# A change to a kernel

A Trainium2 kernel in raw Bass. Each change is traced through the code before it is run; then its result is given, and at the end why.

## The inputs

From the reference program:

~~~python
D_MODEL = 2048
BATCH = 1
SEQ = 256
DEPTH = 2
DEC_BATCH = 8
DEC_SEQ = 8
PAST_LEN = 2048
PAGE_SIZE = 128
N_MIXERS = 2
N_CONV_LAYERS = (DEPTH + 1) // 2
N_MLSTM_LAYERS = DEPTH // 2
CONV_WIDTH = 31
CONV_STATE = CONV_WIDTH - 1
N_HEADS = 8
DV_HEAD = D_MODEL // N_HEADS
DQK_HEAD = DV_HEAD // 2
CHUNK = 64
D_FF = -(-8 * D_MODEL // (3 * 256)) * 256
RMS_EPS = 1e-6
LN_EPS = 1e-5
kernel_name = 'hybrid_conformer_conv_mlstm_decoder_step'
_drawn_inputs = setup_inputs
def setup_inputs(seed: int = 0) -> dict:
    key = jax.random.key(seed)
    ks = iter(jax.random.split(key, 40))
    def nrm(shape, scale):
        return scale * jax.random.normal(next(ks), shape, jnp.float32)
    D = D_MODEL
    NC, NM = N_CONV_LAYERS, N_MLSTM_LAYERS
    HK = N_HEADS * DQK_HEAD
    HV = N_HEADS * DV_HEAD
    return {
        'x_prompt': nrm((BATCH, SEQ, D), 1.0),
        'x_sample': nrm((DEC_BATCH, DEC_SEQ, D), 1.0),
        'cache_conv': nrm((NC, DEC_BATCH, CONV_STATE, D), 0.5),
        'state_C': nrm((NM, DEC_BATCH, N_HEADS, DQK_HEAD, DV_HEAD), 0.3),
        'state_n': nrm((NM, DEC_BATCH, N_HEADS, DQK_HEAD), 0.3),
        'state_m': nrm((NM, DEC_BATCH, N_HEADS), 0.5),
        'conv_w_pw1': nrm((NC, D, 2 * D), D ** -0.5),
        'conv_b_pw1': nrm((NC, 2 * D), 0.02),
        'conv_w_dw': nrm((NC, CONV_WIDTH, D), CONV_WIDTH ** -0.5),
        'conv_b_dw': nrm((NC, D), 0.02),
        'conv_ln_g': 1.0 + nrm((NC, D), 0.05),
        'conv_ln_b': nrm((NC, D), 0.02),
        'conv_w_pw2': nrm((NC, D, D), D ** -0.5),
        'conv_b_pw2': nrm((NC, D), 0.02),
        'mlstm_w_q': nrm((NM, D, HK), D ** -0.5),
        'mlstm_w_k': nrm((NM, D, HK), D ** -0.5),
        'mlstm_w_v': nrm((NM, D, HV), D ** -0.5),
        'mlstm_w_o': nrm((NM, D, HV), D ** -0.5),
        'mlstm_w_i': nrm((NM, D, N_HEADS), D ** -0.5),
        'mlstm_b_i': -3.0 + nrm((NM, N_HEADS), 0.1),
        'mlstm_w_f': nrm((NM, D, N_HEADS), D ** -0.5),
        'mlstm_b_f': 3.0 + nrm((NM, N_HEADS), 0.1),
        'mlstm_g_norm': 1.0 + nrm((NM, HV), 0.05),
        'mlstm_w_out': nrm((NM, HV, D), HV ** -0.5),
        'ffn_w_gate': nrm((DEPTH, D, D_FF), D ** -0.5),
        'ffn_w_up': nrm((DEPTH, D, D_FF), D ** -0.5),
        'ffn_w_down': nrm((DEPTH, D_FF, D), D_FF ** -0.5),
        'norm_mix_pre': 1.0 + nrm((DEPTH, D), 0.05),
        'norm_mix_post': 1.0 + nrm((DEPTH, D), 0.05),
        'norm_ffn_pre': 1.0 + nrm((DEPTH, D), 0.05),
        'norm_ffn_post': 1.0 + nrm((DEPTH, D), 0.05),
    }
def setup_inputs(seed=0):
    import zlib
    import numpy as np
    out = dict(_drawn_inputs(seed))
    spreads = {}
    factors = {}
    for name, (base, spread) in spreads.items():
        noise = np.random.default_rng([zlib.crc32(name.encode()), seed]).standard_normal(out[name].shape)
        drawn = base * np.exp(spread * noise) if base else spread * noise
        out[name] = __import__('jax').numpy.asarray(drawn.astype(out[name].dtype))
    for name, factor in factors.items():
        out[name] = (out[name] * factor).astype(out[name].dtype)
    return out
~~~

## The kernel

This version passes the check below. Parts that the changes do not touch are left out, as marked.

~~~python
from contextlib import ExitStack
import concourse.bass as bass
from concourse import mybir
ALU = mybir.AluOpType
ACT = mybir.ActivationFunctionType
F32 = mybir.dt.float32
F32R = mybir.dt.float32r
P = 128
BIG = -1.0e30
AHEAD = 3
SLOTS = 4
BANKS = 4
# ... lines 13 to 41 left out
):
    _, TP, D = x_prompt.shape
    B, L, _ = x_sample.shape
    TS = B * L
    T = TP + TS
    C = D // P
    _, _, H, DK, DV = state_C.shape
    W = conv_w_dw.shape[1]
    TAIL = W - 1
    DFF = ffn_w_gate.shape[2]
    FC = DFF // P
    assert DK == P and DV == 2 * P and TP == 2 * P and TS <= 64 and C == 2 * H
# ... lines 54 to 73 left out
    with ctx:
        def sem(name):
            return ctx.enter_context(nc.semaphore(name))
        at = [(nc.sbuf_base + 63) // 64 * 64]
        def sb(name, shape, dt=F32, place=None):
            size = 4
            for n in shape[1:]:
                size *= n
            where = at[0] if place is None else place[0]
            nxt = (where + size + 31) // 32 * 32
            if place is None:
                at[0] = nxt
            else:
                place[0] = nxt
            return nc.alloc_sbuf_tensor_at(name, list(shape), dt, offset=where)
# ... lines 89 to 92 left out
        xg = sb("xg", [P, C, T], place=[at[0] - 2 * C * T * 4])
        assert at[0] % 32 == 0 and (C * T * 4) % 32 == 0
        branch_at = [at[0]]
# ... lines 96 to 101 left out
        diags_a = sb("diags_a", [P, 16, P], place=[hi_at + SLOTS * 1024 * 2])
        diags_b = sb("diags_b", [P, 16, P], place=[lo_at + SLOTS * 1024 * 2])
# ... lines 104 to 111 left out
        ones = sb("ones", [P, P])
# ... lines 113 to 123 left out
        acc2 = sb("acc2", [P, 2, T], place=[at[0] - 2 * T * 4])
# ... lines 125 to 132 left out
        mask_s = sb("mask_s", [TS, TS])
        seg = sb("seg", [TS, B])
        assert at[0] <= nc.sbuf_usable_end, at[0]
        here = [shared_at]
        u_smp = sb("u_smp", [P, C, B, TAIL + L], place=here)
        u_rows_at = here[0]
        cache_rows = sb("cache_rows", [B // 2 * TAIL, 2, D], place=here)
        u_spare = [u_rows_at]
        u_rows = sb("u_rows", [TS + TAIL, D], place=u_spare)
        u_new = sb("u_new", [P, C, TS + TAIL], place=u_spare)
        assert u_spare[0] <= here[0]
        u_prm_at = here[0]
        u_prm = sb("u_prm", [P, C, TAIL + TP], place=here)
        x_rows2 = sb("x_rows2", [TS, D], place=[u_prm_at])
        assert here[0] <= shared_end
        x_rows = sb("x_rows", [P, 2, D], place=[branch_at[0]])
        wdw_rows = sb("wdw_rows", [P, 4, P], place=here)
        assert here[0] <= shared_end
        spare = [xl_at]
        pair = lambda name, *shape: sb(name, [P, *shape], place=spare)
        WIN, LANES, WSLOTS = TAIL + L, TP // L + B, 3
        u_win = pair("u_win", WSLOTS, WIN * LANES)
        assert spare[0] <= xl_at + C * T * 4
        xg0 = sb("xg0", [P, C, T], place=[xl_at])
        assert here[0] <= shared_end
        here = [shared_at]
        cell = lambda name, shape: sb(name, shape, place=here)
        hn = cell("hn", [P, C, T])
        qT = cell("qT", [P, T])
        kT = cell("kT", [P, T])
        vT = cell("vT", [P, 2, T])
# ... lines 164 to 171 stand in the diff
        qw_seq = cell("qw_seq", [P, B, TS])
        inter = cell("inter", [2 * TS, DV])
        qn = cell("qn", [P, TS])
        g_state = cell("g_state", [P, B])
        hq = cell("hq", [P, 2, T])
        Cn_prm = cell("Cn_prm", [P, DV + B + 1])
        c_tok = cell("c_tok", [P, 3, H])
        gr_tok = cell("gr_tok", [P, 3, H])
# ... lines 180 to 186 stand in the diff
            row(n) for n in ("i_row", "f_row", "f_abs", "f_min", "b_row", "c_row",
                             "keep_row", "cut_row", "gr_row", "cum_row"))
        m_row = sb("m_row", [H, T], place=[tB_at])
        assert here[0] <= shared_at + C * T * 4
        here = [shared_at]
        y_rows = sb("y_rows", [P, 3, D], place=here)
        PS = ctx.enter_context(nc.psum_tensor("PS", [P, 8, 512], F32))
        v_at = {}
        vec_dmas = []
        for k, (name, ap) in enumerate((("mix_pre", norm_mix_pre), ("mix_post", norm_mix_post),
                                        ("ffn_pre", norm_ffn_pre), ("ffn_post", norm_ffn_post))):
            for l in range(2):
                v_at[f"{name}{l}"] = 2 * C * k + C * l
            vec_dmas.append((2 * C * k, 2 * C, 0, ap.rearrange("l (c p) -> (l c) p", p=P)))
        r0 = 0
        for name, ap, n in (("b_pw1", conv_b_pw1, 2 * C), ("b_dw", conv_b_dw, C), ("ln_g", conv_ln_g, C),
                            ("ln_b", conv_ln_b, C), ("b_pw2", conv_b_pw2, C), ("g_mh", mlstm_g_norm, C)):
            v_at[name] = P + r0
            vec_dmas.append((r0, n, 1, ap.rearrange("l (c p) -> (l c) p", p=P)))
            r0 += n
        vec_rows = [P, r0]
        v_at["w_dw"] = 2 * P
        def vec(name, c, n=1):
            return vcol[:, bass.ds(c + v_at[name], n)]
        raw_in = [sem(f"raw_in{s}") for s in range(SLOTS)]
        hi_done, lo_done, units_used = sem("hi_done"), sem("lo_done"), sem("units_used")
        bank_done = sem("bank_done")
        banks_read = sem("banks_read")
        x_in = [sem("x_in0"), sem("x_in1")]
        vec_in, wdw_in, cache_in, gates_in, C0_in = (sem(n) for n in ("vec_in", "wdw_in", "cache_in", "gates_in", "C0_in"))
        consts_ready, vec_turned, vec_ready = sem("consts_ready"), sem("vec_turned"), sem("vec_ready")
        x_even, x_normed = sem("x_even"), sem("x_normed")
        x_turned, cache_turned, cache_ready = sem("x_turned"), sem("cache_turned"), sem("cache_ready")
        prep_scaled, prep_front, prep_act = sem("prep_scaled"), sem("prep_front"), sem("prep_act")
        prep_sq, prep_hi, prep_lo, prep_sum = sem("prep_sq"), sem("prep_hi"), sem("prep_lo"), sem("prep_sum")
        pair_sum = sem("pair_sum")
        stat_sum, stat_root, stat_inv, ln_step = sem("stat_sum"), sem("stat_root"), sem("stat_inv"), sem("ln_step")
        sums_clear = sem("sums_clear")
        br_out, br_sq, br_acc = sem("br_out"), sem("br_sq"), sem("br_acc")
        up_gate, up_silu, up_prod, up_hi, h_ready = (sem(n) for n in ("up_gate", "up_silu", "up_prod", "up_hi", "h_ready"))
        glu_in, glu_sig, u_laid, conv_step, conv_sq, conv_sum = (
            sem(n) for n in ("glu_in", "glu_sig", "u_laid", "conv_step", "conv_sq", "conv_sum"))
        diag_ready, tail_u, tail_mm, tail_step, tail_out = (
            sem(n) for n in ("diag_ready", "tail_u", "tail_mm", "tail_step", "tail_out"))
        first_front, first_hi = sem("first_front"), sem("first_hi")
        mean_sum, mean_sq = sem("mean_sum"), sem("mean_sq")
        u_packed, u_turned, u_copied, u_out = sem("u_packed"), sem("u_turned"), sem("u_copied"), sem("u_out")
        gate_mm, row_dve, row_act, row_turned, row_cols, n0_turned = (
# ... lines 235 to 241 stand in the diff
        inter_done, inter_ready = sem("inter_done"), sem("inter_ready")
        hq_ready, hq_sq, hq_sum, hq_ln, hq_rs, hn_ready = (
            sem(n) for n in ("hq_ready", "hq_sq", "hq_sum", "hq_ln", "hq_rs", "hn_ready"))
        Cp_done, Cp_read, Cs_done, C_new, n_scaled, n_done = (
            sem(n) for n in ("Cp_done", "Cp_read", "Cs_done", "C_new", "n_scaled", "n_done"))
        o_gate = sem("o_gate")
        C_out, Cp_out, m_out, n_turned, n_copied, y_turned, y_copied, y_out, stored = (
            sem(n) for n in ("C_out", "Cp_out", "m_out", "n_turned", "n_copied", "y_turned", "y_copied", "y_out", "stored"))
        CACHE_TURNS = {3: [0], 4: [1, 2], 5: [3, 4], 6: [5, 6], 7: [7]}
        def landed(phase, k, s):
            return phase.landed0 + 16 * phase.dmas * (k + 1)
        def bank_of(group):
            return (group % 2) * BANKS
        def wait_bank(eng, p, g, m):
            if m < BANKS - 1:
                eng.wait_ge(bank_done, g * 3 + (3 * p.group0 + m + 1))
            else:
                eng.wait_ge(units_used, g * p.units + (p.unit0 + p.units))
        def conv_done(c):
            return (c // 2) * (2 * W) + (2 * W + 1 if c % 2 else 2 * W + 1 - LATE)
        def tap_order():
# ... lines 263 to 269 left out
        def tail_weights(j, slot):
            quads = raw[:, slot, :, :].rearrange("p k (r n) -> p (k r) n", r=2)
            w = conv_w_pw1[0].rearrange("(k p) n -> p k n", p=P)[:, 4 * (j % 4):4 * (j % 4) + 4, :]
            col = (C - 2 + j // 4) * P
            yield quads[:, :, 0:P], w[:, :, col:col + P]
            yield quads[:, :, P:2 * P], w[:, :, D + col:D + col + P]
# ... lines 276 to 279 left out
        def weight_dmas(p, g, j, slot):
            pair = lambda ap: ap.rearrange("(k p) n -> p k n", p=P)
            rows2 = lambda w, first: pair(w)[:, first:first + 2, :]
            half = BANKS // 2 * P
            if p.name == "pw1":
                w = rows2(conv_w_pw1[0], 2 * j)
                yield raw[:, slot, :, 0:half], w[:, :, bass.ds(g * half, half)]
                yield raw[:, slot, :, half:2 * half], w[:, :, bass.ds(g * half + D, half)]
            elif p.name[:2] == "up":
                l, s0 = int(p.name[2]), seg_of[p.name[3]] * P
                yield raw[:, slot, :, 0:half], rows2(ffn_w_gate[l], 2 * j)[:, :, bass.ds(g * half + s0, half)]
                yield raw[:, slot, :, half:2 * half], rows2(ffn_w_up[l], 2 * j)[:, :, bass.ds(g * half + s0, half)]
            elif p.name == "qkv":
                yield raw[:, slot, :, 0:P], rows2(mlstm_w_q[0], 2 * j)[:, :, bass.ds(g * P, P)]
                yield raw[:, slot, :, P:2 * P], rows2(mlstm_w_k[0], 2 * j)[:, :, bass.ds(g * P, P)]
                yield raw[:, slot, :, 2 * P:4 * P], rows2(mlstm_w_v[0], 2 * j)[:, :, bass.ds(g * DV, DV)]
# ... lines 296 to 307 left out
        def _(sp):
# ... lines 309 to 313 left out
            def load(p, g, j, k_in_phase, n):
                slot = j % SLOTS if p.units % SLOTS == 0 else k_in_phase % SLOTS
                if p is ph["pw1"] or isinstance(n, int) and n < UNSPLIT + SLOTS:
# ... lines 317 to 344 left out
        def _(pool):
# ... lines 346 to 350 left out
            g.memset(ones[:, :], 1.0).then_inc(consts_ready, 1)
# ... lines 352 to 375 left out
            g.memset(mask_s[:, :], 0.0)
# ... lines 377 to 380 left out
            g.affine_select(out=mask_s[:, :], in_=mask_s[:, :], compare_op=ALU.is_ge, fill=BIG, base=0,
# ... lines 382 to 385 left out
            g.affine_select(out=mask_s[:, :], in_=mask_s[:, :], compare_op=ALU.is_ge, fill=BIG, base=0,
                            pattern=[[-L, B], [0, L]], channel_multiplier=1)
            last = g.affine_select(out=seg[:, :], in_=seg[:, :], compare_op=ALU.is_ge, fill=0.0, base=L - 1,
                                   pattern=[[L, B]], channel_multiplier=-1)
            last.then_inc(masks_ready, 1)
            pool.wait_ge(masks_ready, 3)
            g.tensor_copy(fold[0:TS, :], ident[0:TS, 0:TS]).then_inc(fold_ready, 1)
            pool.wait_ge(fold_ready, 1)
            g.tensor_copy(fold[TS:2 * TS, :], ident[TS:2 * TS, TS:2 * TS]).then_inc(fold_ready, 1)
            pool.wait_ge(fold_ready, 2)
            pool.wait_ge(stat_root, 2)
            g.memset(accA[:, :], 0.0).then_inc(conv_sum, 1)
            g.memset(accB[:, :], 0.0).then_inc(conv_sum, 1)
            def conv_sums(c):
                pool.wait_ge(conv_sq, c + 1)
                pool.wait_ge(conv_sum, 2 * c + 2)
                g.tensor_tensor(accA[:, :], accA[:, :], branch[:, c, :], ALU.add).then_inc(conv_sum, 1)
                g.tensor_tensor(accB[:, :], accB[:, :], sq[:, 0, c % 2, :], ALU.add).then_inc(conv_sum, 1)
            for c in range(C - 4):
                conv_sums(c)
            pool.wait_ge(u_copied, C // 4)
            for b in range(B):
                pool.dma_start(conv_sample[0, b, TAIL - L:TAIL, :], u_rows[b * L:(b + 1) * L, :]).then_inc(u_out, 16)
            pool.dma_start(conv_prompt[0, 0, :, :], u_rows[TS:TS + TAIL, :]).then_inc(u_out, 16)
            pool.wait_ge(prep_front, C // 2 * prep_no["qkv"] + 1)
# ... lines 411 to 419 stand in the diff
            g.memset(cut_row[:, TP:T:L], BIG).then_inc(masks_ready, 1)
            pool.wait_ge(row_dve, M_STEPS)
            with nc.allow_non_contiguous_dma(reason="64 stabilisers"):
                pool.dma_start(m_prompt.rearrange("l b h -> h (l b)"), m_row[:, TP - 1:TP]).then_inc(m_out, 16)
                pool.dma_start(m_sample[0].rearrange("b h -> h b"), m_row[:, TP + L - 1:T:L]).then_inc(m_out, 16)
            def states(h, last):
                pool.wait_ge(C_new, h * B + B)
                pool.wait_ge(Cp_read, h + 1)
                pool.dma_start(C_prompt[0, 0, bass.ds(h, 1), :, :].rearrange("h k v -> k (h v)"), Cn_prm[:, 0:DV]).then_inc(Cp_out, 16)
                pool.dma_start(C_sample[0, :, bass.ds(h, 1), :, :].rearrange("b h k v -> k (b h) v"), C0[:, :, :]).then_inc(C_out, 16)
                pool.wait_ge(Cp_out, h * 16 + 16)
                pool.wait_ge(C_out, h * 16 + 16)
                if not last:
                    pool.dma_start(C0[:, :, :], state_C[0, :, bass.ds(h + 1, 1), :, :].rearrange("b h k v -> k (b h) v")).then_inc(C0_in, 16)
            with pool.Fori(0, H - 1) as h:
                states(h, False)
            states(H - 1, True)
            pool.wait_ge(n_copied, 1)
            pool.dma_start(n_sample[0].rearrange("b h k -> (b h) k"), vrows[0:B * H, 0, :]).then_inc(stored, 16)
            pool.dma_start(n_prompt[0].rearrange("b h k -> (b h) k"), vrows[B * H:B * H + H, 0, :]).then_inc(stored, 16)
            pool.wait_ge(Cp_out, 16 * H)
            pool.wait_ge(C_out, 16 * H)
# ... lines 442 to 444 left out
        def window(p, w, split, before):
            fixed = isinstance(w, int)
            for j in range(p.units):
# ... lines 448 to 450 left out
                if p is ph["pw1"] and not (fixed and w * p.units + k >= UNSPLIT):
# ... lines 452 to 465 left out
        def _(act):
            s = nc.scalar
            def split(p, quad, slot, n):
# ... lines 469 to 471 left out
                s.activation(hi[:, slot, :, :], raw[:, slot, :, :], ACT.Copy).then_inc(hi_done, 1)
# ... lines 473 to 477 left out
            def squares(p, local, group):
                b = bank_of(group)
                for m in range(BANKS):
                    chunk = local * BANKS + m
                    written = br_out if m < BANKS - 1 else banks_read
                    if p.name in ("pw2", "out"):
# ... lines 484 to 486 left out
                        else:
                            ins = s.activation(branch[:, chunk, :], PS[:, b + m, 0:T], ACT.Copy)
# ... lines 489 to 492 left out
            def last_squares(p, group):
                local, b = p.groups - 1, bank_of(group)
                s.activation(warm[:, 1:2], ones[:, 0:1], ACT.Abs_reciprocal_sqrt)
# ... lines 496 to 516 left out
            def plain_out(p, local, group):
                wait_bank(act, p, local, BANKS - 1)
                b = bank_of(group)
                s.activation(branch[:, bass.ds(local * BANKS, BANKS), :], PS[:, bass.ds(b, BANKS), 0:T],
                             ACT.Copy).then_inc(banks_read, 1)
# ... lines 522 to 524 left out
            def up_second_half(e, chunk):
                act.wait_ge(up_prod, e + 1)
                s.activation(hh[:, bass.ds(chunk, 2), :], tB[:, :, :], ACT.Copy).then_inc(up_hi, 1)
# ... lines 528 to 543 left out
            def lay_window(c):
# ... lines 545 to 548 left out
                s.activation(grid[:, :, 0:TP // L], past, ACT.Copy)
                s.activation(grid[:, :, TP // L:LANES], u_smp[:, c, :, :].rearrange("p b t -> p t b"),
                             ACT.Copy).then_inc(u_laid, 1)
# ... lines 552 to 555 left out
            def lay_diags():
                for i in range(2):
                    for d, j in tail_taps(i):
                        s.activation(diag(d), ident[:, :], ACT.Copy, scale=vec("w_dw", C - 2 + i + j * C)).then_inc(diag_ready, 1)
# ... lines 560 to 578 left out
            def prep(name, j):
                q = C // 2 * prep_no[name] + j
                if name in ("pw1", "up0a", "qkv", "up1a"):
# ... lines 582 to 584 left out
                    for c in (2 * j, 2 * j + 1):
# ... lines 586 to 590 left out
                        last = s.activation((xg0 if name == "pw1" else xh)[:, c, :], x[:, c, :], ACT.Copy,
# ... lines 592 to 595 left out
                elif name == "pw2":
# ... lines 597 to 606 left out
                    s.activation(xh[:, 2 * j:2 * j + 2, :], sq[:, j % 2, :, :], ACT.Copy).then_inc(prep_hi, 1)
                elif name == "out":
                    act.wait_ge(prep_front, q + 1)
                    s.activation(xh[:, 2 * j:2 * j + 2, :], hn[:, 2 * j:2 * j + 2, :], ACT.Copy).then_inc(prep_hi, 1)
# ... lines 611 to 627 left out
            def cache_turn(j):
                act.wait_ge(cache_turned, j + 1)
                for i in range(2):
                    last = s.activation(u_smp[:, 2 * j + i, :, 0:TAIL], PS[:, 6 + j % 2, i * B * TAIL:(i + 1) * B * TAIL].rearrange(
                        "p (b t) -> p b t", b=B), ACT.Copy)
# ... lines 633 to 658 left out
            for b in range(B):
                s.activation(u_new[:, :, b * L:(b + 1) * L], u_smp[:, :, b, TAIL:TAIL + L], ACT.Copy)
            s.activation(u_new[:, :, TS:TS + TAIL], u_prm[:, :, TP:TP + TAIL], ACT.Copy).then_inc(u_packed, 1)
# ... lines 662 to 669 left out
            def u_copy(k):
                act.wait_ge(u_turned, k + 1)
                s.activation(u_rows[:, 512 * k:512 * (k + 1)], PS[0:TS + TAIL, 4 + k, :], ACT.Copy).then_inc(u_copied, 1)
# ... lines 673 to 682 left out
            def ffn(l, k_stat, prev):
# ... lines 684 to 687 left out
                for up, down, start in ((a, da, 0), (b, db, 0)):
# ... lines 689 to 691 left out
                    if up is b:
# ... lines 693 to 697 left out
                        before[C // 4 + 1] = [lambda: up_first_half(up_first[a.name])]
                        before[C // 4 + 2] = [lambda: up_second_half(up_first[a.name], 0)]
                        window(a, 1, split, before)
                    with act.Fori(1 if up is b else 2, up.groups - 1) as w:
                        window(up, w, split, up_window(w))
                    window(up, up.groups - 1, split, up_window(up.groups - 1))
                    window(down, 0, split, up_window(up.groups))
                    for w in range(1, down.groups):
                        f = plain_out if down is da else squares
                        window(down, w, split, {0: [lambda: f(down, w - 1, down.group0 + w - 1)]})
            act.wait_ge(u_out, 16 * (B + 1))
            ffn(0, 3, ph["pw2"])
            p = ph["qkv"]
            def row_gates():
                act.wait_ge(row_dve, 4)
                s.activation(f_abs[:, :], f_abs[:, :], ACT.Exp, scale=-1.0).then_inc(row_act, 1)
                act.wait_ge(row_act, 1)
                s.activation(f_abs[:, :], f_abs[:, :], ACT.Ln, bias=1.0).then_inc(row_act, 1)
                act.wait_ge(row_dve, M_STEPS)
                s.activation(rows[:, T + TS:2 * T + TS], m_row[:, :], ACT.Exp, scale=-1.0)
                act.wait_ge(row_dve, M_STEPS + 3)
                s.activation(rows[:, T:T + TS], rows[:, T:T + TS], ACT.Exp)
# ... lines 720 to 729 stand in the diff
                act.wait_ge(den_done, h + 1)
                s.activation(root[:, :], PS[:, 6, 0:T], ACT.Abs).then_inc(den_abs, 1)
                act.wait_ge(hq_ready, h + 1)
                s.activation(sq[:, 0, :, :], hq[:, :, :], ACT.Square).then_inc(hq_sq, 1)
            def cell_norm(h):
                act.wait_ge(hq_sum, h + 1)
                s.activation(root[:, :], PS[:, 6, 0:T], ACT.Ln, bias=eps[:, 0:1], scale=1.0 / DV).then_inc(hq_ln, 1)
                act.wait_ge(hq_ln, h + 1)
                s.activation(root[:, :], root[:, :], ACT.Exp, scale=-0.5).then_inc(hq_rs, 1)
                act.wait_ge(Cp_done, h + 1)
                s.activation(Cn_prm[:, :], PS[:, 4, 0:DV + B + 1], ACT.Copy).then_inc(Cp_read, 1)
            def cell_before(h):
                return {1: [lambda: cell_top(h)], 3: [lambda: cell_den(h)], 4: [lambda: cell_norm(h)]}
            before = preps("qkv", [lambda: stat_rx(6, p.group0), row_gates])
            before[0] = [lambda: last_squares(ph["down0b"], p.group0 - 1), lambda: post_root(5, p.group0)] + before[0]
            window(p, 0, split, before)
            with act.Fori(1, p.groups) as w:
                window(p, w, split, cell_before(w - 1))
            p = ph["o"]
            window(p, 0, split, cell_before(H - 1))
            def o_gates(local):
                act.wait_ge(banks_read, ph["o"].group0 + local + 1)
# ... lines 752 to 767 left out
            for k in range(C // 4):
                for t in range(3):
                    n = P if t < 2 else TS
                    act.wait_ge(y_turned, 3 * k + t + 1)
                    s.activation(y_rows[0:n, t, 512 * k:512 * (k + 1)], PS[0:n, (3 * k + t) % 8, :], ACT.Copy).then_inc(y_copied, 1)
        @block.vector
        def _(dve):
            v = nc.vector
            done = [None]
            def split(p, quad, slot, n):
                dve.wait_ge(hi_done, n + (1 - UNSPLIT))
                v.tensor_tensor(lo[:, slot, :, :], raw[:, slot, :, :], hi[:, slot, :, :].bitcast(F32),
                                ALU.subtract).then_inc(lo_done, 1)
# ... lines 781 to 844 left out
            def up_part3(e, chunk):
                dve.wait_ge(up_hi, e + 1)
                v.tensor_tensor(hl[:, bass.ds(chunk, 2), :], tB[:, :, :], hh[:, bass.ds(chunk, 2), :].bitcast(F32),
                                ALU.subtract).then_inc(h_ready, 1)
# ... lines 849 to 933 left out
            def less_mean(j):
                two = slice(2 * j, 2 * j + 2)
                v.tensor_tensor(branch[:, two, :], branch[:, two, :], wide(tA[:, 0, :]), ALU.subtract).then_inc(ln_step, 1)
# ... lines 937 to 973 left out
            def prep_back_part(name, j):
# ... lines 975 to 979 left out
                if name in ("pw2", "out"):
                    src = sq[:, j % 2, :, :] if name == "pw2" else hn[:, two, :]
                    v.tensor_tensor(xl[:, two, :], src, xh[:, two, :].bitcast(F32), ALU.subtract).then_inc(prep_lo, 1)
                else:
                    pre = {"pw1": "mix_pre0", "up0a": "ffn_pre0", "qkv": "mix_pre1", "up1a": "ffn_pre1"}[name]
                    for c in (2 * j, 2 * j + 1):
                        if split_pair:
                            dve.wait_ge(*((prep_hi, k + 1) if c else (first_hi, posts.index(name) + 1)))
                        last = v.scalar_tensor_tensor(out=xl[:, c, :], in0=x[:, c, :], scalar=vec(pre, c),
                                                      in1=xh[:, c, :].bitcast(F32), op0=ALU.mult, op1=ALU.subtract)
# ... lines 990 to 1036 left out
            v.scalar_tensor_tensor(out=root[:, :], in0=PS[:, 3, 0:T], scalar=1.0 / D, in1=tA[:, 1, :],
                                   op0=ALU.mult, op1=ALU.subtract).then_inc(ln_step, LN_VAR - 1)
# ... lines 1039 to 1055 left out
            def ffn(l, k_inv, prev):
# ... lines 1057 to 1059 left out
                for up, down in ((a, da), (b, db)):
# ... lines 1061 to 1065 left out
                    if up is b:
# ... lines 1067 to 1079 left out
                    if down is db:
                        last[3] = [lambda: clear_acc()]
                    window(down, 0, split, last)
                    for w in range(1, down.groups):
                        window(down, w, split, {} if down is da else {0: [lambda: add_branch(db, w - 1, db.group0 + w - 1)]})
# ... lines 1085 to 1087 left out
            def steps():
# ... lines 1089 to 1103 left out
                link(v.tensor_tensor(f_row[:, :], f_min[:, :], f_abs[:, :], ALU.subtract))
                link(v.tensor_tensor_scan(b_row[:, :], keep_row[:, :], f_row[:, :], 0.0, ALU.mult, ALU.add))
                link(v.tensor_tensor(c_row[:, :], i_row[:, :], b_row[:, :], ALU.subtract))
# ... lines 1107 to 1112 left out
                assert k[0] == M_STEPS, k[0]
                link(v.tensor_tensor(by_seq(rows[:, T:T + TS]), m0_wide, by_seq(rows[:, TP:T]), ALU.subtract))
                link(v.tensor_scalar(gr_row[:, 0:TP], c_row[:, 0:TP], rows[:, TP - 1:TP], None, ALU.subtract))
                m_last = rows[:, TP + L - 1:T:L].rearrange("h (b t) -> h b t", t=1).broadcast_to([H, B, L])
                link(v.tensor_tensor(by_seq(gr_row[:, TP:T]), by_seq(c_row[:, TP:T]), m_last, ALU.subtract))
                dve.wait_ge(row_turned, 1)
                cols = lambda r, k: PS[0:r, 5, k:k + 3 * H].rearrange("p (t h) -> p t h", t=3)
                for k0, dst in ((0, c_tok), (3 * H, gr_tok)):
# ... lines 1121 to 1125 left out
                dve.wait_ge(gates_in, 16 * 6)
                g_pre = vcol[:, v_at["mix_pre1"]:v_at["mix_pre1"] + C].rearrange("p (c n) -> p c n", n=1).broadcast_to([P, C, 40])
                v.tensor_tensor(w_if[:, :, :], w_if[:, :, :], g_pre, ALU.mult).then_inc(w_if_ready, 1)
            w_if_scale()
            def head_out(h):
                fence()
                v.tensor_scalar(rows_h[:, :], rows[:, :], ident[0:H, bass.ds(h, 1)], None, ALU.mult).then_inc(head_rows, 1)
            def qk_out(h):
                wait_bank(dve, ph["qkv"], h, 0)
                v.scalar_tensor_tensor(out=qT[:, :], in0=PS[:, 0, 0:T], scalar=float(DK) ** -0.5, in1=rx[:, :],
                                       op0=ALU.mult, op1=ALU.mult).then_inc(qkv_read, 1)
                wait_bank(dve, ph["qkv"], h, 1)
                v.tensor_tensor(kT[:, :], PS[:, 1, 0:T], rx[:, :], ALU.mult).then_inc(qkv_read, 1)
            def v_out(h):
                for i in range(2):
                    wait_bank(dve, ph["qkv"], h, 2 + i)
                    v.tensor_tensor(vT[:, i, :], PS[:, 2 + i, 0:T], rx[:, :], ALU.mult).then_inc(
                        banks_read if i else qkv_read, 1)
            def cell_top(h):
                dve.wait_ge(tables, h + 1)
                col = lambda t, n, r=P: t[0:r, n, bass.ds(h, 1)]
                v.scalar_tensor_tensor(out=prob[:, 0:TP], in0=mask_p[:, :], scalar=col(c_tok, 0), in1=PS[:, 6, 0:TP],
# ... lines 1148 to 1154 stand in the diff
                qw = bass.AP(tensor=qw_seq, offset=0, ap=[[B * TS, P], [TS + L, B], [1, L]])
                v.tensor_tensor(qw, by_seq(qT[:, TP:T]), by_seq(PS[:, 6, T:T + TS]), ALU.mult).then_inc(qw_ready, 1)
                dve.wait_ge(qw_ready, h + 1)
                n_head = n0T[:, :].rearrange("p (b h) -> p h b", b=B)[:, bass.ds(h, 1), :].rearrange("p h b -> p (h b)")
                v.tensor_tensor(by_seq(qn[:, :]), qw,
                                n_head.rearrange("p (b t) -> p b t", t=1).broadcast_to([P, B, L]), ALU.mult).then_inc(qn_ready, 1)
                dve.wait_ge(kv_turned, h + 1)
                v.tensor_scalar(kw[0:TS, 2, :], PS[0:TS, 6, T + TS:T + TS + P], col(gr_tok, 2, TS), None, ALU.mult).then_inc(kw_ready, 1)
                for t in range(2):
                    v.tensor_scalar(kw[:, t, :], PS[:, 4, t * P:(t + 1) * P], col(gr_tok, t), None, ALU.mult)
                v.tensor_copy(v_tok[0:TS, 2, 0:DV], PS[0:TS, 4, 2 * P:4 * P]).then_inc(kw_ready, 1)
                dve.wait_ge(kw_ready, h * 2 + 2)
                v.tensor_tensor(kw_seq[:, :, :], kw[0:TS, 2, :].rearrange("s (a k) -> s a k", a=1).broadcast_to([TS, B, DK]),
# ... lines 1168 to 1175 stand in the diff
                dve.wait_ge(den_max, h + 1)
                v.reciprocal(tC[:, 1, :], tC[:, 0, :]).then_inc(den_inv, 1)
                dve.wait_ge(den_inv, h + 1)
                dve.wait_ge(num_done, h + 1)
                v.tensor_tensor(hq[:, :, :], PS[:, 4:6, 0:T], wide(tC[:, 1, :]), ALU.mult).then_inc(hq_ready, 1)
            def cell_squares(h):
                dve.wait_ge(hq_sq, h + 1)
                v.tensor_tensor(sq[:, 1, 0, :], sq[:, 0, 0, :], sq[:, 0, 1, :], ALU.add).then_inc(hq_add, 1)
            def cell_norm(h):
                dve.wait_ge(hq_rs, h + 1)
                for i in range(2):
                    last = v.scalar_tensor_tensor(out=hn[:, h * 2 + i, :], in0=hq[:, i, :],
                                                  scalar=vec("g_mh", h * 2 + i), in1=root[:, :], op0=ALU.mult, op1=ALU.mult)
                last.then_inc(hn_ready, 1)
                n_head = lambda t: t[:, 0:B * H].rearrange("p (b h) -> p h b", b=B)[:, bass.ds(h, 1), :].rearrange("p h b -> p (h b)")
                v.tensor_tensor(tC[:, 0, 0:B], n_head(n0T), g_state[:, :], ALU.mult).then_inc(n_scaled, 1)
                dve.wait_ge(n_scaled, h + 1)
                dve.wait_ge(Cp_read, h + 1)
                v.tensor_tensor(n_head(n_new), tC[:, 0, 0:B], Cn_prm[:, DV + 1:DV + 1 + B], ALU.add)
                v.tensor_copy(n_new[:, bass.ds(h + B * H, 1)], Cn_prm[:, DV:DV + 1]).then_inc(n_done, 1)
            def cell_state(h, pair):
                dve.wait_ge(Cs_done, h * (B // 2) + (pair // 2 * 2 + 2))
                for i in range(2):
                    b = pair + B // 2 * i
                    v.scalar_tensor_tensor(out=C0[:, b, :], in0=C0[:, b, :], scalar=g_state[:, b:b + 1],
                                           in1=PS[:, 5 + 2 * i, pair % 2 * DV:(pair % 2 + 1) * DV], op0=ALU.mult, op1=ALU.add).then_inc(C_new, 1)
# ... lines 1202 to 1240 left out
        def _(pe):
            mm, turn = nc.tensor.matmul, nc.tensor.transpose
            def unit(p, g_bank, j, slot, quad, n, rhs_hi, rhs_lo, free=None):
                if p is ph["pw1"]:
# ... lines 1245 to 1248 left out
                for m in range(BANKS):
                    if free is not None:
# ... lines 1251 to 1253 left out
                    for kk in range(2):
                        k = 2 * j + kk
                        begin, end = k == 0, last_unit and kk == 1
                        if p is ph["pw1"]:
                            ins = mm(out, raw[:, slot, kk, cols], rhs_hi[:, k, :], start=begin, stop=end, skip_group_check=True)
                            continue
                        mm(out, hi[:, slot, kk, cols], rhs_hi[:, k, :], start=begin, stop=False, skip_group_check=True)
                        mm(out, hi[:, slot, kk, cols], rhs_lo[:, k, :], start=False, stop=False, skip_group_check=True)
                        ins = mm(out, lo[:, slot, kk, cols], rhs_hi[:, k, :], start=False, stop=end, skip_group_check=True)
# ... lines 1263 to 1265 left out
            def group(p, g, before=None, single=False, rep=0):
# ... lines 1267 to 1269 left out
                if p is ph["pw1"]:
# ... lines 1271 to 1273 left out
                if single and not (p is ph["qkv"] and isinstance(g, int) and g == 0):
                    heads = g if p is ph["qkv"] else H
# ... lines 1276 to 1286 left out
            def phase(p, first=None, single=False):
                start = 0
                if first is not None:
# ... lines 1290 to 1293 left out
            def sum_over_features(out, src, **kw_):
                return mm(out, ones[:, :], src, skip_group_check=True, **kw_)
# ... lines 1296 to 1312 left out
            def keep_clock(bank, n):
                for _ in range(n):
                    sum_over_features(PS[:, bank, 0:T], ones_row[:, :], start=True, stop=True)
# ... lines 1316 to 1354 left out
            def cache_turn(j):
# ... lines 1356 to 1361 left out
                half = B // 2 * TAIL
                for i in range(2):
                    c = 2 * j + i
                    for r in range(2):
                        ins = turn(PS[:, 6 + j % 2, (2 * i + r) * half:(2 * i + r + 1) * half], cache_rows[:, r, c * P:(c + 1) * P],
                                   ident[0:half, 0:half])
# ... lines 1368 to 1384 left out
            for j in range(p.units):
                slot, half = j % SLOTS, j // 4
                pe.wait_ge(raw_in[slot], landed(p, g * 2 + half, slot))
                quads = raw[:, slot, :, :].rearrange("p k (r n) -> p (k r) n", r=2)
                for m in range(2):
                    for kk in range(4):
                        k = 4 * (j % 4) + kk
                        ins = mm(PS[:, BANKS + 2 * half + m, 0:T], quads[:, kk, m * P:(m + 1) * P], xg[:, k, :],
                                 start=k == 0, stop=k == C - 1, skip_group_check=True)
# ... lines 1394 to 1399 left out
            def pe_taps(i):
                c = C - 2 + i
                pe.wait_ge(u_laid, c + 1)
                for d, j in tail_taps(i):
                    ins = mm(PS[:, i, 0:T], diag(d), u_win[:, c % WSLOTS, j * LANES:j * LANES + T],
                             start=j == W - PE_TAPS[i], stop=j == W - 1, skip_group_check=True)
# ... lines 1406 to 1452 left out
            def gates(j):
                if j == 0:
                    pe.wait_ge(w_if_ready, 2)
                for c in (2 * j, 2 * j + 1):
                    ins = mm(PS[0:40, 6, 0:T], w_if[:, c, :], x[:, c, :], start=(c == 0), stop=(c == C - 1), skip_group_check=True)
                if j == C // 2 - 1:
                    ins.then_inc(gate_mm, 1)
            def turn_rows():
                pe.wait_ge(fold_ready, 2)
                pe.wait_ge(row_act, 3)
                for k0, src in ((0, c_row), (3 * H, gr_row)):
                    for t in range(3):
                        n = P if t < 2 else TS
                        turn(PS[0:n, 5, k0 + t * H:k0 + (t + 1) * H], src[:, t * P:t * P + n], ident[0:H, 0:H])
                turn(PS[:, 5, 6 * H:6 * H + B * H], n0_rows[:, :], ident[0:B * H, 0:B * H]).then_inc(row_turned, 1)
            def cell_top(h):
                pe.wait_ge(head_rows, h + 1)
                mm(PS[:, 6, 0:T + TS], ones[0:H, :], rows_h[:, 0:T + TS], start=True, stop=True, skip_group_check=True).then_inc(tables, 1)
                pe.wait_ge(banks_read, h + (ph["qkv"].group0 + 1))
                mm(PS[:, 7, 0:TP], kT[:, 0:P], qT[:, 0:TP], start=True, stop=True, skip_group_check=True)
                mm(PS[:, 7, TP:TP + P], kT[:, P:TP], qT[:, P:TP], start=False, stop=True, skip_group_check=True)
                mm(PS[0:TS, 7, 3 * P:3 * P + TS], kT[:, TP:T], qT[:, TP:T], start=False, stop=True, skip_group_check=True).then_inc(scores, 1)
                for t in range(2):
                    turn(PS[:, 4, t * P:(t + 1) * P], kT[:, t * P:(t + 1) * P], ident[:, :])
                    for i in range(2):
                        if t and i:
                            pe.wait_ge(qw_ready, h + 1)
                        turn(PS[:, 5, (2 * t + i) * P:(2 * t + i + 1) * P], vT[:, i, t * P:(t + 1) * P], ident[:, :])
                for i in range(2):
# ... lines 1482 to 1496 stand in the diff
                             skip_group_check=True)
# ... lines 1498 to 1508 stand in the diff
                ins.then_inc(num_done, 1)
            def state_pair(h, pair):
                for i in range(2):
                    tokens = slice(i * TS // 2, (i + 1) * TS // 2)
                    ins = mm(PS[:, 5 + 2 * i, pair % 2 * DV:(pair % 2 + 1) * DV], kw_seq[tokens, pair + B // 2 * i, :],
                             v_tok[tokens, 2, 0:DV], start=pair % 2 == 0, stop=True, skip_group_check=True)
                ins.then_inc(Cs_done, 1)
            def cell_norm(h):
                pe.wait_ge(hq_add, h + 1)
                mm(PS[:, 6, 0:T], ones[:, :], sq[:, 1, 0, :], start=True, stop=True, skip_group_check=True).then_inc(hq_sum, 1)
                mm(PS[:, 4, 0:DV + 1], kw[:, 0, :], v_tok[:, 0, :], start=True, stop=False, skip_group_check=True)
                mm(PS[:, 4, 0:DV + 1], kw[:, 1, :], v_tok[:, 1, :], start=False, stop=True, skip_group_check=True)
                mm(PS[:, 4, DV + 1:DV + 1 + B], kw[0:TS, 2, :], seg[:, :], start=False, stop=True,
                   skip_group_check=True).then_inc(Cp_done, 1)
                state_pair(h, 0)
                state_pair(h, 1)
            def cell_state(h):
                pe.wait_ge(C_new, h * B + 4)
                state_pair(h, 2)
                state_pair(h, 3)
            def cell_before(h):
                return {1: [lambda: cell_top(h)], 4: [lambda: cell_num(h)], 6: [lambda: cell_norm(h)], 7: [lambda: cell_state(h)]}
# ... lines 1531 to 1590 left out
~~~

## The check

Each version is built for the chip and then run in the instruction-level simulator with its race detector on. The run must end, and the outputs must be finite and agree with the reference within bounds. A version can fail by a data race, a semaphore race, a deadlock, NaN or inf, wrong values, a read of memory that it has not written, or a refusal by the build. The simulator fills memory that was never written with NaN and refuses most reads of bytes that still belong to an earlier tile.

## Change 1, to the kernel above

~~~diff
--- before.py
+++ after.py
@@ -164,8 +164,7 @@
         v_tok = cell("v_tok", [P, 3, DV + 1])
         kw = cell("kw", [P, 3, DK])
         kw_seq = cell("kw_seq", [TS, B, DK])
-        prob = cell("prob", [P, 3 * P])
-        prob_s = cell("prob_s", [TS, TS])
+        prob = cell("prob", [P, 3 * P + TS])
         rows = cell("rows", [H, 2 * T + TS])
         rows_h = cell("rows_h", [H, 2 * T + TS])
         C0 = cell("C0", [P, B, DV])
@@ -180,7 +179,14 @@
         tC = cell("tC", [P, 2, T])
         n0T = cell("n0T", [P, B * H])
         n_new = cell("n_new", [P, B * H + H])
+        ones_r = sb("ones_r", [P, P], F32R, place=here)
         assert here[0] <= shared_end, (here[0], shared_end)
+        here = [branch_at[0]]
+        prob_h = sb("prob_h", [P, 3 * P + TS], F32R, place=here)
+        prob_l = sb("prob_l", [P, 3 * P + TS], F32R, place=here)
+        v_h = sb("v_h", [P, 3, DV], F32R, place=here)
+        v_l = sb("v_l", [P, 3, DV], F32R, place=here)
+        assert here[0] <= branch_at[0] + C // 2 * T * 4
         here = [shared_at]
         row = lambda name, n=T: sb(name, [H, n], place=here)
         i_row, f_row, f_abs, f_min, b_row, c_row, keep_row, cut_row, gr_row, cum_row = (
@@ -235,7 +241,7 @@
             sem(n) for n in ("gate_mm", "row_dve", "row_act", "row_turned", "row_cols", "n0_turned"))
         fold_ready, qkv_read, hq_add = sem("fold_ready"), sem("qkv_read"), sem("hq_add")
         masks_ready, w_if_ready = sem("masks_ready"), sem("w_if_ready")
-        head_rows, tables, scores, kv_turned = sem("head_rows"), sem("tables"), sem("scores"), sem("kv_turned")
+        head_rows, tables, scores, prob_split, prob_h_ready, v_split, kv_turned = sem("head_rows"), sem("tables"), sem("scores"), sem("prob_split"), sem("prob_h_ready"), sem("v_split"), sem("kv_turned")
         decay_in, decay_exp, qw_ready, qn_ready = sem("decay_in"), sem("decay_exp"), sem("qw_ready"), sem("qn_ready")
         kw_ready, kw_seq_ready, v_ready, prob_ready = sem("kw_ready"), sem("kw_seq_ready"), sem("v_ready"), sem("prob_ready")
         den_done, den_abs, den_max, den_inv, num_done = (sem(n) for n in ("den_done", "den_abs", "den_max", "den_inv", "num_done"))
@@ -411,9 +417,12 @@
             pool.dma_start(C0[:, :, :], state_C[0, :, 0, :, :].rearrange("b k v -> k b v")).then_inc(C0_in, 16)
             g.memset(qw_seq[:, :, :], 0.0)
             g.memset(v_tok[:, :, DV:DV + 1], 1.0)
+            g.tensor_copy(ones_r[:, :], ones[:, :])
             g.memset(keep_row[:, :], 1.0)
             g.memset(cut_row[:, :], 0.0).then_inc(masks_ready, 1)
             pool.wait_ge(masks_ready, 4)
+            g.memset(v_tok[TS:2 * TS, 2, 0:DV], 0.0)
+            g.memset(prob[TS:2 * TS, 3 * P:3 * P + TS], 0.0)
             g.memset(keep_row[:, 0:1], 0.0)
             g.memset(keep_row[:, TP:T:L], 0.0)
             g.memset(cut_row[:, 0:1], BIG)
@@ -720,10 +729,15 @@
                 s.activation(gr_row[:, :], gr_row[:, :], ACT.Exp).then_inc(row_act, 1)
             def cell_top(h):
                 act.wait_ge(decay_in, h + 1)
-                s.activation(prob[:, :], prob[:, :], ACT.Exp)
-                s.activation(prob_s[:, :], prob_s[:, :], ACT.Exp).then_inc(decay_exp, 1)
+                s.activation(prob[:, 0:3 * P], prob[:, 0:3 * P], ACT.Exp)
+                s.activation(prob[0:TS, 3 * P:], prob[0:TS, 3 * P:], ACT.Exp).then_inc(decay_exp, 1)
                 act.wait_ge(kv_turned, h + 1)
                 s.activation(v_tok[:, 0:2, 0:DV], PS[:, 5, :].rearrange("p (t v) -> p t v", t=2), ACT.Copy).then_inc(v_ready, 1)
+                act.wait_ge(v_ready, h + 1)
+                act.wait_ge(kw_ready, h * 2 + 2)
+                s.activation(v_h[:, :, :], v_tok[:, :, 0:DV], ACT.Copy).then_inc(v_split, 1)
+                act.wait_ge(prob_ready, h + 1)
+                s.activation(prob_h[:, :], prob[:, :], ACT.Copy).then_inc(prob_h_ready, 1)
             def cell_den(h):
                 act.wait_ge(inter_done, h + 1)
                 s.activation(inter[:, :], PS[0:2 * TS, 6, 0:DV], ACT.Copy).then_inc(inter_ready, 1)
@@ -1148,7 +1162,7 @@
                                        op0=ALU.add, op1=ALU.subtract)
                 v.scalar_tensor_tensor(out=prob[:, TP:TP + P], in0=mask_p[:, 0:P], scalar=col(c_tok, 1), in1=PS[:, 6, P:TP],
                                        op0=ALU.add, op1=ALU.subtract)
-                v.scalar_tensor_tensor(out=prob_s[:, :], in0=mask_s[:, :], scalar=col(c_tok, 2, TS), in1=PS[0:TS, 6, TP:T],
+                v.scalar_tensor_tensor(out=prob[0:TS, 3 * P:], in0=mask_s[:, :], scalar=col(c_tok, 2, TS), in1=PS[0:TS, 6, TP:T],
                                        op0=ALU.add, op1=ALU.subtract).then_inc(decay_in, 1)
                 v.tensor_copy(g_state[:, :], PS[:, 6, T + L - 1:T + TS:L])
                 by_seq = lambda ap: ap.rearrange("p (b t) -> p b t", b=B)
@@ -1168,8 +1182,12 @@
                                 seg[:, :].rearrange("s (b a) -> s b a", a=1).broadcast_to([TS, B, DK]), ALU.mult).then_inc(kw_seq_ready, 1)
                 dve.wait_ge(decay_exp, h + 1)
                 dve.wait_ge(scores, h + 1)
-                v.tensor_tensor(prob[:, :], prob[:, :], PS[:, 7, 0:3 * P], ALU.mult)
-                v.tensor_tensor(prob_s[:, :], prob_s[:, :], PS[0:TS, 7, 3 * P:3 * P + TS], ALU.mult).then_inc(prob_ready, 1)
+                v.tensor_tensor(prob[:, 0:3 * P], prob[:, 0:3 * P], PS[:, 7, 0:3 * P], ALU.mult)
+                v.tensor_tensor(prob[0:TS, 3 * P:], prob[0:TS, 3 * P:], PS[0:TS, 7, 3 * P:3 * P + TS], ALU.mult).then_inc(prob_ready, 1)
+                dve.wait_ge(v_split, h + 1)
+                v.tensor_tensor(v_l[:, :, :], v_tok[:, :, 0:DV], v_h[:, :, :], ALU.subtract)
+                dve.wait_ge(prob_h_ready, h + 1)
+                v.tensor_tensor(prob_l[:, :], prob[:, :], prob_h[:, :], ALU.subtract).then_inc(prob_split, 1)
             def cell_den(h):
                 dve.wait_ge(den_abs, h + 1)
                 v.tensor_tensor(tC[:, 0, :], root[:, :], PS[:, 7, 0:T], ALU.max).then_inc(den_max, 1)
@@ -1482,15 +1500,21 @@
                     turn(PS[0:TS, 4, (2 + i) * P:(3 + i) * P], vT[:, i, TP:T], ident[:, :])
                 turn(PS[0:TS, 6, T + TS:T + TS + P], kT[:, TP:T], ident[:, :]).then_inc(kv_turned, 1)
             def cell_num(h):
-                pe.wait_ge(prob_ready, h + 1)
+                pe.wait_ge(prob_split, h + 1)
                 pe.wait_ge(kw_seq_ready, h + 1)
                 pe.wait_ge(v_ready, h + 1)
                 pe.wait_ge(qn_ready, h + 1)
                 pe.wait_ge(C0_in, h * 16 + 16)
-                def intra(bank, lhs):
-                    mm(PS[:, bank, 0:TP], lhs(0, P), prob[:, 0:TP], start=True, stop=False, skip_group_check=True)
-                    mm(PS[:, bank, P:TP], lhs(1, P), prob[:, TP:TP + P], start=False, stop=False, skip_group_check=True)
-                    mm(PS[:, bank, TP:T], lhs(2, TS), prob_s[:, :], start=False, stop=False, skip_group_check=True)
+                def intra(bank, products):
+                    for lhs, rhs in products:
+                        mm(PS[:, bank, 0:TP], lhs(0), rhs[:, 0:TP], start=rhs is products[0][1] and lhs is products[0][0],
+                           stop=False, skip_group_check=True)
+                        mm(PS[:, bank, P:TP], lhs(1), rhs[:, TP:TP + P], start=False, stop=False, skip_group_check=True)
+                        mm(PS[:, bank, TP:T], lhs(2), rhs[:, 3 * P:], start=False, stop=False, skip_group_check=True)
+                def values(i):
+                    vh, vl = (lambda t: v_h[:, t, half(i)]), (lambda t: v_l[:, t, half(i)])
+                    return (vh, prob_h), (vh, prob_l), (vl, prob_h)
+                one = lambda t: ones_r[:, :]
                 for b in range(B):
                     half = slice(b % 2 * TS, (b % 2 + 1) * TS)
                     ins = mm(PS[half, 6, 0:DV], qw_seq[:, b, :], C0[:, b, :], start=(b < 2), stop=(b >= B - 2),
@@ -1498,11 +1522,11 @@
                 ins.then_inc(inter_done, 1)
                 mm(PS[:, 7, 0:T], ones[0:H, :], rows_h[:, T + TS:2 * T + TS], start=True, stop=True, skip_group_check=True)
                 half = lambda i: slice(i * P, (i + 1) * P)
-                intra(4, lambda t, n: v_tok[0:n, t, half(0)])
+                intra(4, values(0))
                 pe.wait_ge(inter_ready, h + 1)
-                intra(6, lambda t, n: ones[0:n, :])
+                intra(6, ((one, prob_h), (one, prob_l)))
                 mm(PS[:, 6, TP:T], ones[:, :], qn[:, :], start=False, stop=True, skip_group_check=True).then_inc(den_done, 1)
-                intra(5, lambda t, n: v_tok[0:n, t, half(1)])
+                intra(5, values(1))
                 for i in range(2):
                     ins = mm(PS[:, 4 + i, TP:T], inter[:, half(i)], fold[:, :], start=False, stop=True,
                              skip_group_check=True)
~~~

### Trace

1. The hunks.
- `prob` grows to `[P, 448]` and `prob_s` goes.
- `ones_r` (F32R) is added at the end of the cell area. `prob_h`, `prob_l`, `v_h` and `v_l` (F32R) go on the first half of `branch`.
- Semaphores `prob_split`, `prob_h_ready` and `v_split` are added.
- Pool copies `ones` to `ones_r` and zeroes `v_tok[64:128, 2, 0:256]` and `prob[64:128, 384:448]`.
- ACT `cell_top` exps the new slices, then writes `v_h` and `prob_h`, with four new waits.
- DVE `cell_top` uses the new slices, then writes `v_l` and `prob_l`.
- PE `cell_num` waits for `prob_split`, and `intra` loops over products into banks 4, 6 and 5.

2. Space on `branch`. T = 256 + 64 = 320 and C = 16. `prob_h` and `prob_l` take 448·4 = 1792 bytes each, and `v_h` and `v_l` take 3·256·4 = 3072 each. The total is 9728, against 8·320·4 = 10240, so the assert holds.

3. Space in the cell area.
- `hn` 20480, `qT`+`kT` 2560, `vT` 2560, `v_tok` 3104, `kw` 1536, `kw_seq` 4096 and `prob` 1792 give 36128.
- `rows` and `rows_h` add 5632, `C0` 8192, `qw_seq` 2048, `inter` 1024, `qn` 256 and `g_state` 32, giving 53312.
- `hq` 2560, `Cn_prm` 1088, the two token tables 192, `tC` 2560, `n0T` 256, `n_new` 288 and `ones_r` 512 give 60768.
- The net growth is 512 bytes, since `prob_s` only moved into `prob`. `shared_end` is set in left-out lines, so the limit cannot be formed. The other printed layout there needs 19456+16384+18304+2048 = 56192, which is no bound from above.

4. Names. Does any use of `prob_s` survive? Allocation, Exp, decay, score multiply and matmul all change in the diff, and no printed line outside it uses the name.

5. Is every byte of the full-height reads written? `v_h` reads `v_tok[:, :, 0:DV]` on 128 partitions. Blocks 0 and 1 come from the ACT copy of bank 5, and block 2 on partitions 0–63 from DVE `v.tensor_copy(v_tok[0:TS, 2, 0:DV], ...)`. Partitions 64–127 come from the Pool memset. `prob_h` reads `prob[:, :]`: columns 0:384 are written on all partitions by DVE, columns 384:448 on 0–63 by DVE and on 64–127 by the memset. No later write touches the zeroed parts, because the Exp, decay and multiply use `0:TS`. Both stay zero for all eight heads.

6. Are the Pool writes ordered before those reads? They precede `g.memset(cut_row[:, TP:T:L], BIG).then_inc(masks_ready, 1)`, which takes the count to 5. The Trainium skill's GPSIMD page says each core starts N+1 only after its share of N, and completion joins all eight cores, so the later increment covers the earlier memsets. The scan over `keep_row` needs that fifth increment; its wait is in left-out lines. Everything in the cell follows the scan through `head_rows`, `tables` and `decay_in`. `ones_r` is covered likewise. Its source `ones` was written before the `masks_ready >= 3` wait by the same Pool queue.

7. Do the memsets hit bytes still in use by the previous phase? `prob` lies between `kw_seq` and `rows`, and Pool has passed `prep_front` for qkv. That wait already precedes the writes to `v_tok`, `qw_seq` and `C0` on either side. The row tiles use 10·1280 = 12800 bytes, inside `hn`, so they do not overlap `prob` or `v_tok`.

8. Deadlock in the first cell, h = 0.
- DVE increments `decay_in` to 1, waits for `tables`, raises `qw_ready`, waits `kv_turned >= 1`, raises `kw_ready` to 2, waits for `decay_exp` and `scores`, raises `prob_ready` to 1, then waits `v_split >= 1`.
- ACT waits `decay_in`, raises `decay_exp`, waits `kv_turned`, raises `v_ready`, waits `v_ready >= 1` and `kw_ready >= 2`, and raises `v_split`. It then waits `prob_ready >= 1` and raises `prob_h_ready`. DVE then raises `prob_split`.
- PE raises `scores` and `kv_turned` in its own `cell_top`, needing only `head_rows`, `banks_read` and `qw_ready`.
- All are acyclic. ACT already waited for `decay_in` and `kv_turned` inside the same DVE `cell_top`, so the window position adds no new wait on a split: between `decay_in` and `prob_ready` DVE runs no `split`.

9. Counts for h = 3 and h = 7. `kw_ready` rises twice per head, so 8 and 16 match `h*2+2`. Each new semaphore rises once per head from one engine, 4 and 8 match `h + 1`, so no other increment can meet a wait.

10. Reuse across heads. PE reads the halves in `cell_num(h)`, ending at `num_done`. DVE waits `num_done` for `hq`, and ACT waits `hq_ready` and `hq_sum` before `cell_top(h+1)`, so neither rewrites early. DVE writes `prob` for h+1 only after `prob_h_ready` for h. ACT rewrites `v_tok` blocks 0–1 after `decay_in >= h+2`, which comes after `v_l` was computed.

11. Same-engine reads. ACT reads its own `v_tok` write after `act.wait_ge(v_ready, h + 1)`. DVE reads its `prob` write after `prob_h_ready`, which ACT raises only past `prob_ready`, so completion is carried round. `v_l` has no increment of its own, but `prob_l` follows it on DVE's strict FIFO and raises `prob_split`. The later V op does not start until the pipe empties unless unheld; the inputs and outputs all start in quadrant 0. The existing `kw` block signals in the same fashion, though that alone closes nothing. Here the FIFO does.

12. Python closures. `values` uses `half`, which is a slice in the `b` loop and a lambda later. Both `values(0)` and `values(1)` are called after the lambda is bound, so late binding gives the lambda.

13. PSUM bits. For bank 4 the products are (vh, prob_h), (vh, prob_l) and (vl, prob_h). The start test is true only for the first, since the second differs in `rhs` and the third in `lhs`. The PSUM page has `first_mm` clear the whole bank: columns 0:256 are set, 128:256 accumulate and 256:320 overwrite, then all add. In `intra`, bank 6 has one start, after `inter_ready`. The qn and `inter` products then add on columns 256:320.

14. Bank conflicts. Bank 4 is read by DVE before `kw_ready`, which precedes `prob_split`. Bank 5 is read by ACT before `v_ready`. Bank 7 is read by DVE in the score multiply before `prob_split`, and PE rewrites it after that wait. All are ordered.

15. Values. vh·ph + vh·pl + vl·ph drops only the low·low term. With K = 128 for the sample block, zero rows of `prob` kill `ones_r` rows 64–127.

16. Operand legality. The F32R tiles are written by ACT, DVE and Pool as F32R and paired F32R with F32R in matmul. DVE reads `v_h` and `prob_h` without the `.bitcast(F32)` used on `hi` and `xh`. The Trainium skill does not say this is refused. Reading without a cast gives the same rounded value, so the subtract is right.

17. Overlay life of `branch`. Earlier users are the down0b residual, done before qkv inputs are ready. Later, `out` drains into it after the last cell. Where `o_gates` writes is left out. Group 0 of `o` drains after window 0, behind the last cell's norm steps on ACT.

18. Weighing. No printed line shows a fault. The riskiest new access is ACT's full-height read of `prob` and `v_tok`, closed by the Pool memsets ahead of the fifth `masks_ready`. Remaining doubts are the unseen users of `branch`, `shared_end`, and the unbitcast F32R reads. The forecast is a pass.

Verdict before the run: it passes the check (chance of passing: 77 in 100).

### Result

The version passed the check.

## Why change 1 passed

A near version failed with a data race:

~~~text
RaceCondition: Single-core race (core 0)
READ(branch_53) without proper synchronization with prior op WRITE(ones_r_122) which is Pool instruction #86, but this READ is only synchronized with Pool instructions through #73.
Prior Instruction I-2203 :  PL TensorCopy out=[dt.float32r@ones_r_122_set:[[128, 128], [1, 128]]] in=[dt.float32@ones_64_set:[[128, 128], [1, 128]]] 
Current Instruction I-6531 : DVE TensorTensor out=[dt.float32@branch_53_set+1920:[[5120, 128], [1, 640]]] in=[dt.float32@branch_53_set+1920:[[5120, 128], [1, 640]], dt.float32@rp_70_set:[[320, 128], [0, 2], [1, 320]]] op=AluOpType.mult  update:S[prep_scaled]++1
~~~

From that version to this one:

~~~diff
--- before.py
+++ after.py
@@ -180,4 +180,5 @@
         n0T = cell("n0T", [P, B * H])
         n_new = cell("n_new", [P, B * H + H])
+        ones_r = sb("ones_r", [P, P], F32R, place=here)
         assert here[0] <= shared_end, (here[0], shared_end)
         here = [branch_at[0]]
@@ -186,5 +187,4 @@
         v_h = sb("v_h", [P, 3, DV], F32R, place=here)
         v_l = sb("v_l", [P, 3, DV], F32R, place=here)
-        ones_r = sb("ones_r", [P, P], F32R, place=here)
         assert here[0] <= branch_at[0] + C // 2 * T * 4
         here = [shared_at]
~~~

The weak place is where `ones_r` lies, because Pool writes it early. Pool starts this block after `pool.wait_ge(prep_front, C // 2 * prep_no["qkv"] + 1)`, a count that stands for the first qkv prep step only. Later steps may still scale `branch` in place.

In the near version `ones_r` followed `v_l` on `branch`, at bytes 9728 to 10240. The message names the Pool copy into `ones_r` as instruction #86, and a DVE multiply on `branch` that starts at element 1920 and covers 640. That is chunks 6 and 7, bytes 7680 to 10240, so the last 512 bytes overlap. DVE was ordered with Pool only through #73. That it is a qkv prep step is likely; the call is in left-out lines.

Here `ones_r = sb("ones_r", [P, P], F32R, place=here)` stands before `here = [branch_at[0]]`, in the cell area. Pool then writes nothing over `branch`. The four tiles left there are written by ACT and DVE in `cell_top`, behind `decay_in`, `v_ready` and `prob_ready`, and `cell_top` of head 0 runs in the window after the one that holds the preps. The deciding rule comes from the message and the code: accesses by two engines to the same bytes, at least one of them a write, need a semaphore path.

On a chip. No chip run of this version is shown, and a pass in the simulator leaves that open.

The trace in hindsight. The forecast was right. Steps 2, 8, 10 and 13 carry the pass for capacity, progress, reuse and PSUM bits. The trace never asked why `ones_r`, the one new tile that Pool writes, must stay off `branch`; step 17 treated the overlay without separating Pool's early write from the writes in `cell_top`, and step 18 named another access as riskiest.

Step 1 is false in "with four new waits": ACT gains three, on `v_ready`, `kw_ready` and `prob_ready`. Step 8 has one order reversed: DVE waits for `tables` first and raises `decay_in` after it. The chain stays acyclic, since PE raises `tables` after `head_rows` alone.

Steps 3, 6 and 17 rested partly on left-out lines: `shared_end`, the wait for the fifth `masks_ready`, and other users of `branch`. The pass settles these for the checker, and settles the F32R reads without `.bitcast(F32)` as accepted by the build.

To carry over. When new tiles are overlaid on a live buffer, check for each one which engine writes it first and what that engine's wait counts; a wait for the first step of a loop does not free chunks that later steps still use.
